# A change to a kernel

A Trainium2 kernel in raw Bass. Each change is traced through the code before it is run; then its result is given, and at the end why.

## The inputs

From the reference program:

~~~python
D_MODEL = 1024
BATCH = 1
SEQ = 512
DEPTH = 1
GRID_W = 64
CTX_LEN = 256
CHUNK = 128
RET_HEADS = 4
RET_DK = 128
RET_DV = 128
ML_HEADS = 4
ML_DH = 128
RET_W = RET_HEADS * RET_DK
RET_VW = RET_HEADS * RET_DV
ML_W = ML_HEADS * ML_DH
N_ML_GATES = 4 * ML_HEADS
FFN_HIDDEN = -((-8 * D_MODEL) // (3 * 256)) * 256
ROPE_BASE = 10000.0
EPS = 1e-6
IN_WIDTHS = (RET_W, RET_W, RET_VW, RET_VW, ML_W, ML_W, ML_W, ML_W, N_ML_GATES, D_MODEL, D_MODEL)
IN_COLS = sum(IN_WIDTHS)
DEPTH_2 = 4
N_MIXERS = 3
N_A = (DEPTH_2 + 2) // 3
N_B = (DEPTH_2 + 1) // 3
N_C = DEPTH_2 // 3
NORM_EPS = 1e-6
Q_BLOCK = 128
NEG_INF = -1e30
MOD_GAIN = 0.5
A_HEADS = 8
A_Q_RANK = 512
A_KV_RANK = 256
A_NOPE = 128
A_ROPE = 64
A_VDIM = 128
A_WIDTH = A_HEADS * A_VDIM
A_IN = A_Q_RANK + A_KV_RANK + A_ROPE + A_WIDTH
B_HEADS = 16
B_KV_HEADS = 4
B_GROUP = B_HEADS // B_KV_HEADS
B_HDIM = 64
B_WINDOW = 128
B_BLOCK = 128
B_WIDTH = B_HEADS * B_HDIM
B_KVW = B_KV_HEADS * B_HDIM
C_WIDTH = D_MODEL
def setup_inputs(seed=0):
    out = dict(first_inputs(seed))
    for name, value in second_inputs(seed + 1).items():
        if name != "x":
            out[name + "_2"] = value
    return out
def setup_inputs(seed=0):
    import zlib
    import numpy as np
    out = dict(_drawn_inputs(seed))
    spreads = {}
    factors = {'norm1_gain': 5.105,
     'norm2_gain': 8.0,
     'g_pre_2': 7.23,
     'g_post_2': 8.0,
     'a_g_q_2': 8.0,
     'a_g_kv_2': 8.0,
     'b_sink_2': 8.0,
     'c_conv_b_2': 5.258,
     'c_f_freq_2': 8.0}
    for name, (base, spread) in spreads.items():
        noise = np.random.default_rng([zlib.crc32(name.encode()), seed]).standard_normal(out[name].shape)
        drawn = base * np.exp(spread * noise) if base else spread * noise
        out[name] = __import__('jax').numpy.asarray(drawn.astype(out[name].dtype))
    for name, factor in factors.items():
        out[name] = (out[name] * factor).astype(out[name].dtype)
    return out
~~~

## The kernel

This version passes the check below. Parts that the changes do not touch are left out, as marked.

~~~python
import math
from collections import deque
from contextlib import ExitStack
import numpy as np
import concourse.bass as bass
from concourse import mybir
F32 = mybir.dt.float32
F32R = mybir.dt.float32r
ALU = mybir.AluOpType
ACT = mybir.ActivationFunctionType
AX = mybir.AxisListType
P = 128
# ... lines 13 to 33 left out
    def up(self, *names, by=1):
        if not self.counted:
            self.n += by
            for x in names:
                self.at[x] = self.n
                if isinstance(x, Place):
                    x.by = self
        return self.sem, by
    def of(self, name):
        return self.sem, self.at[name] if self.counted else self.at.get(name, 0)
# ... lines 44 to 49 left out
    def take(self):
        return Place(*self.free.popleft())
# ... lines 52 to 55 left out
    def drop(self, *places):
        for x in places:
            self.free.append((x.i, x))
class Gate:
    def __init__(self, engine):
        self.engine, self.top = engine, {}
    def wait_ge(self, sem, n):
        if n > self.top.get(sem.name, 0):
            self.top[sem.name] = n
            if self.engine is not None:
                self.engine.wait_ge(sem, n)
# ... lines 67 to 76 left out
def build_program(nc, I, O):
# ... lines 78 to 85 left out
    act = Signal(sem("act_stage_done"))
# ... lines 87 to 110 left out
    onesr = sb([P, P], F32R, name="onesr")
    zeror = sb([P, P], F32R, name="zeror")
    ident = sb([P, P], name="ident")
# ... lines 114 to 116 left out
    TMP = sb([P, NT, T], name="tmp")
# ... lines 118 to 120 left out
    ps = ctx.enter_context(nc.psum_tensor("ps", [P, 8, 512], F32))
# ... lines 122 to 125 left out
    s0 = ExitStack()
# ... lines 127 to 193 left out
    H2 = {1: [sb([P, NX], name="h2", stack=sC) for _ in range(2)], 0: [sb([P, NC_], name="h2c", stack=sC) for _ in range(2)]}
    W3 = [sb([P, 512], name="w3", stack=sC) for _ in range(2)]
    KF0 = sb([P, 4, 2, 2, 256], name="kf", stack=sC)
# ... lines 197 to 212 left out
    def col(name, i=0, n=1, p0=0, p1=P):
        a, _ = CAT[name]
        return cols[p0:p1, a + i:a + i + n]
# ... lines 216 to 223 left out
    banks, tmps = Ring(8), Ring(NT)
    mring, smr = Ring(NM), Ring(4)
    def stage(kind, *args):
        order.append((kind, args))
# ... lines 228 to 333 left out
    def wide_stages(n, nk, rhs, src, groups, evac, off=0, warm=()):
        gs = [Tile(nk, rhs, src, groups, off) for _ in range(n)]
        gs[0].warm = warm
# ... lines 337 to 381 left out
        bk = [banks.take() for _ in cs]
# ... lines 383 to 515 left out
        rs, bk, at = {}, {}, {}
# ... lines 517 to 584 left out
        bk = [banks.take() for _ in range(2)]
# ... lines 586 to 790 left out
    for half in range(2):
# ... lines 792 to 821 left out
        bk = [[banks.take()] for _ in range(2)]
# ... lines 823 to 828 left out
        sx, sc, both = normed(0)
# ... lines 830 to 898 left out
        bk, R = [banks.take()], tmps.take()
# ... lines 900 to 1130 left out
        bank = g.banks[i]
# ... lines 1132 to 1384 left out
    TAB = {1: HHf[:, 0:4096], 0: HHf[:, 4096:5120]}
# ... lines 1386 to 1399 left out
    def hyena(l, before, att_free):
        plain.update(i for i, x in enumerate(tiles) if isinstance(x, tuple) and x[0] in ("long", "short"))
        wt["limit"] = max(plain)
        def network(a, b, free):
# ... lines 1404 to 1408 left out
            stage("sine", a, 1, bk, n, i, j)
# ... lines 1410 to 1416 left out
            stage("sine", a, 2, bk, n, i, j)
            banks.drop(bk)
            tmps.drop(i)
            stage("net_split", a, n, j, free)
            tmps.drop(j)
            yield
        def conv(c):
            def evac(g):
                t = tmps.take()
                stage("conv3", c, g, t)
# ... lines 1427 to 1451 left out
        def spectra(m, following):
# ... lines 1453 to 1464 left out
            for half in range(2):
                for k in range(nt):
                    bk, t = banks.take(), tmps.take()
                    stage("filter", m, half, k, nt, bk, t, p, free)
# ... lines 1469 to 1475 left out
                for b in range(nt // 2):
# ... lines 1477 to 1482 left out
                    stage("kf", m, half, b, nt, seg, bk, kf_, kf_at[m], t, free)
# ... lines 1484 to 1486 left out
            spec[m] = (dve, ("kf", m, 1, nt // 2 - 1))
# ... lines 1488 to 1496 left out
        def convolve(m):
# ... lines 1498 to 1501 left out
            s0 = held[m, 0]
            for o in range(2):
                sl = [tmps.take() for _ in range(1 + seg)]
                stage("fold", m, o, n, s0, sl)
                yield
                for k in range(nt // 2):
                    bk = banks.take()
                    stage("z_turn", m, o, k, n, bk, sl, seg)
# ... lines 1510 to 1512 left out
                ib = [banks.take() for _ in range(1 + seg)]
                for f in range(nt):
                    bk = banks.take()
                    stage("forward", m, o, f, seg, bk)
                    if f:
                        stage("inverse", m, o, f - 1, seg, ib)
                    i, j = tmps.take(), tmps.take()
                    stage("spectrum", m, o, f, seg, bk, i, j, kf_, spec[m], kf_at[m] if o == 1 and f == nt - 1 else None)
                    banks.drop(bk)
                    tmps.drop(i, j)
                    yield
# ... lines 1524 to 1530 stand in the diff
                    kfr[seg].drop(kf_at[m])
                    stage("z_out", l, m, a, n, q, s0)
                    ups[seg].drop(s0)
                load_u(seg)
            yield
        def gate(c):
            def evac(g):
                box["g"] = g
                silu_evac(l, c)(g)
# ... lines 1540 to 1566 left out
        stage("tables_fill", 1)
        stage("tables_fill", 0)
# ... lines 1569 to 1594 left out
    before = mla(0, 0, enter_0, True, start_free)
    before = swa(1, before, tail(0))
    before = hyena(2, before, tail(1))
# ... lines 1598 to 1601 left out
    before = mla(3, 1, enter_3, False, tail(2))
# ... lines 1603 to 1607 left out
    def wait_all(w, *marks):
        for m in marks:
            if m is None:
                continue
            if isinstance(m, Place):
                w.wait_ge(*emptied(m))
            elif isinstance(m, tuple) and isinstance(m[0], Signal):
                w.wait_ge(*m[0].of(m[1]))
            else:
                wait_all(w, *m)
    def fold_at(n, sl, c):
        return TMP[:, sl[c].i, 0:n] if n == NX else TMP[:, sl[0].i, n * c:n * c + n]
    def inv_at(n, ib, c):
        return ps[:, ib[c].i, 0:n] if n == NX else ps[:, ib[0].i, n * c:n * c + n]
    def tensor_program(e, w):
# ... lines 1623 to 1626 left out
        def warm(place, *paced):
            w.wait_ge(*act.of("zeror"))
            w.wait_ge(*emptied(place))
            for mark, n in paced:
                wait_all(w, mark)
                for _ in range(n):
                    e.matmul(ps[:, place.i, :], zeror[:, :], onesr[:, 0:1].broadcast_to([P, 512]), start=True, stop=True)
# ... lines 1634 to 1653 left out
        def gain_sum(bk, j, t):
# ... lines 1655 to 1659 left out
            e.matmul(ps[:, bk.i, 0:NX], COEF[:, 15:16].broadcast_to([P, P]), TMP[:, t.i, NC_:T], start=False, stop=True).then_inc(*pe.up("gain_sum", j))
# ... lines 1661 to 1721 left out
        def ml_cols(bk):
            w.wait_ge(*dve.of("ml_a"))
            w.wait_ge(*pool.of("ident"))
            for tt in range(6):
# ... lines 1726 to 1728 left out
                x = e.transpose(ps[:, p.i, (tt % 4) * P:(tt % 4) * P + P], GT[:, tt * P:tt * P + P], ident[:, :])
                if tt in (3, 5):
                    x.then_inc(*pe.up(("ml_cols", tt // 4)))
        def row(r):
            return ident[:, r:r + 1].broadcast_to([P, P])
# ... lines 1734 to 1754 left out
        def ml_floors(b):
            w.wait_ge(*act.of("ml_floor"))
            w.wait_ge(*emptied(b))
            for j in range(4):
                x = e.transpose(ps[:, b.i, j * P:j * P + P], BC[:, NC_ + j * P:NC_ + j * P + P], ident[:, :])
# ... lines 1760 to 1823 left out
        def turn(u, c, n, b, p):
            w.wait_ge(*emptied(b))
            last = 2 * c + n == len(u["keys"])
            for s in range(2):
                w.wait_ge(*dve.of(("prob", u["l"], u["h"], u["qt"], s)))
                for q in range(n):
                    o = (2 * q + s) * P
                    x = e.transpose(ps[:, b.i, o:o + P], TMP[:, u["t"][s].i, (2 * c + q) * P:(2 * c + q + 1) * P], ident[:, :])
# ... lines 1832 to 1848 left out
            w.wait_ge(*s_fw.of("fw"))
            w.wait_ge(*emptied(bk))
            e.matmul(ps[0:64, bk.i, 0:n], FW[0:33, 0, :], TMP[0:33, z.i, 0:n], start=True, stop=True).then_inc(*pe.up(("net", a, 1), z))
        def net_2(a, n, j, bk):
            w.wait_ge(*act.of(("sine", a, 1)))
            w.wait_ge(*emptied(bk))
            e.matmul(ps[0:64, bk.i, 0:n], FW[:, 1, :], TMP[0:64, j.i, 0:n], start=True, stop=True).then_inc(*pe.up(("net", a, 2), j))
        def filter_(m, half, k, nt, bk, t, p, free):
            seg = 1 - m // 4
# ... lines 1858 to 1864 stand in the diff
            kr_ = kr_of(m)
            for k in range(nt):
                par, k2 = k // (nt // 2), k % (nt // 2)
                L = weights_at(g, k)
                if k2 == 0:
                    w.wait_ge(*emptied(bk[par]))
                x = e.matmul(ps[:, bk[par].i, :], L, kr_[:, 512 * k:512 * k + 512], start=k2 == 0, stop=k2 == nt // 2 - 1)
                if k < nt - 1:
                    done(x, g, k, False)
            x.then_inc(*pe.up(("tab", m, half, b), *[("w", i) for i in ends.get((g, nt - 1), [])]))
        def z_turn(m, o, k, n, bk, sl, seg):
# ... lines 1876 to 1879 left out
            for g in range(2):
                for c in range(2):
                    t = fold_at(n, sl, c)[:, h * g + k * P:h * g + k * P + P]
                    x = e.transpose(ps[:, bk.i, (2 * g + c) * P:(2 * g + c + 1) * P], t, ident[:, :])
# ... lines 1884 to 1897 left out
        def inverse(m, o, f, seg, ib):
# ... lines 1899 to 1901 left out
            w.wait_ge(*s_tab[2 * seg + 1].of(("inv", seg)))
            y = YR[seg][f % 2]
            for c in range(2):
                if f == 0:
                    wait_all(w, ib)
                for g in range(2):
                    first = g == 0 and (seg == 1 or c == 0)
                    last = g == 1 and (seg == 1 or c == 1)
                    x = e.matmul(inv_at(n, ib, c)[:, h * g:h * g + h], y[:, 256 * g + P * c:256 * g + P * c + P], table("inv", seg, g, f, 0, h),
                                 start=f == 0 and first, stop=f == nt - 1 and last)
            x.then_inc(*pe.up(("inv", m, o, f)))
        do = {"shift": shift, "zeros": zeros, "sum_squares": sum_squares, "gain_sum": gain_sum, "plain_sum": plain_sum, "product": product, "tokens": tokens, "r_score": r_score, "r_value": r_value,
              "head_sum": head_sum, "ml_cols": ml_cols, "ml_max": ml_max, "m_score": m_score, "m_value": m_value, "ml_floors": ml_floors, "m_den": m_den, "m_row": m_row,
              "out_sum": out_sum, "score": score, "turn": turn, "value": value, "net_in": net_in, "net_2": net_2, "filter": filter_,
              "tab": tab, "z_turn": z_turn, "forward": forward, "inverse": inverse}
# ... lines 1917 to 1919 left out
    def scalar_program(e, w):
        A = e.activation
        def begin():
# ... lines 1923 to 1929 left out
            A(onesr[:, :], ones[:, :], ACT.Copy)
            A(zeror[:, :], ones[:, :], ACT.Copy, scale=0.0).then_inc(*act.up("zeror"))
# ... lines 1932 to 1957 left out
        def weights(m):
# ... lines 1959 to 1964 left out
            A(WSLOT[i][0], raw[:, m % NR, :], ACT.Copy).then_inc(*whi.up(m))
        def coef1():
            w.wait_ge(*s_cols.of("cols"))
            A(LGT, col("decay", 0, 8), ACT.Abs).then_inc(*act.up("lg0"))
# ... lines 1969 to 1975 left out
        def split(g, b, src, hi, lo, scale, name, place, extra=None):
            wait_all(w, (pe, g), place, extra)
            A(hi, src, ACT.Copy, scale=1.0 if scale is None else scale).then_inc(*act.up(name))
        def rope(g, b, src, cs, cs_mark, scale, swap, j, m, name):
            wait_all(w, (pe, g), m)
            A(TMP[:, m.i, 0:src.shape[1]], src, ACT.Copy).then_inc(*act.up(("rope", name), b))
        def rope_split(m, n, hi, lo, name, free):
            wait_all(w, (dve, ("roped", name)), free)
            A(hi, TMP[:, m.i, 0:n], ACT.Copy).then_inc(*act.up(name))
        def evict(g, b, src, dst, scale, name, place):
            wait_all(w, (pe, g), place)
            A(dst, src, ACT.Copy, scale=scale).then_inc(*act.up(name, b))
        def rope_plain(g, b, src, scale, j, m, dst, name, place):
            wait_all(w, (pe, g), j)
            for d, s, c in SW64:
                x = A(TMP[d:d + c, j.i, 0:NX], src[s:s + c, :], ACT.Copy, scale=scale)
# ... lines 1992 to 2002 left out
        def r_out(h, o):
            wait_all(w, (pe, ("r_value", h, 5)), h0)
            A(F[:, h, 0:NX], ps[:, o.i, :], ACT.Copy).then_inc(*act.up(("r_out", h), o))
# ... lines 2006 to 2018 left out
        def gates(g, bk, t):
            wait_all(w, (pe, g), t)
            for i, (a, b) in enumerate(SEGS):
                A(TMP[:, t.i, a:b], ps[:, bk[i].i, 0:b - a], ACT.Identity, bias=col("gate_b")).then_inc(*act.up(("gates", i), bk[i]))
# ... lines 2023 to 2034 left out
        def ml_max(h, d, b):
# ... lines 2036 to 2042 left out
            A(MBB[:, h % 2, d, :], ps[:, b.i, :], ACT.Copy).then_inc(*act.up(("mb", h, d), b))
# ... lines 2044 to 2060 left out
        def m_row(h, d, b, m):
            w.wait_ge(*pe.of(("m_row", h, d)))
            A(TMP[:, m.i, 0:NX], ps[:, b.i, :], ACT.Copy).then_inc(*act.up(("m_row", h, d), b))
# ... lines 2064 to 2066 left out
        def y_split(h):
# ... lines 2068 to 2070 left out
            A(YP[0][:, h, :], F[:, h, 0:NX], ACT.Copy).then_inc(*act.up(("y", h)))
# ... lines 2072 to 2076 left out
        def merge_split(c, g):
            wait_all(w, (dve, ("merge", c)), (pe, g))
            A(HH[:, c, 0:NX], F[:, c, 0:NX], ACT.Copy, scale=0.5).then_inc(*act.up(("Hm", c)))
# ... lines 2080 to 2082 left out
        def ffn_split(half, jj, t):
# ... lines 2084 to 2086 left out
            A(HB[0][:, jj, :], TMP[:, t.i, 0:NX], ACT.Copy).then_inc(*act.up(("hid", half, jj)))
        def setup2(t):
            w.wait_ge(*pool.of("ident"))
            A(identr[:, :], ident[:, :], ACT.Copy).then_inc(*act.up("identr"))
            w.wait_ge(*s_ptmp[t.i].of("amask"))
            A(MSK2[:, :], TMP[:, t.i, 0:384], ACT.Copy).then_inc(*act.up("setup2", t))
        def cq(l, c, g, free):
            wait_all(w, (pe, g), free)
            for i, ((a, b), p) in enumerate(zip(g.groups, g.banks)):
                A(CQ[:, c, a:b], ps[:, p.i, 0:b - a], ACT.Copy).then_inc(*act.up(("cq", l, c, a), p))
        def rope_raw(g, b, src, m, r, dst, name):
            wait_all(w, (pe, g), r)
            for d, s, c in SW32:
                x = A(TMP[d:d + c, r.i, 0:NX], src[s:s + c, :], ACT.Copy)
            x.then_inc(*act.up(("rot", name)))
        def raw_copy(g, b, src, dst, name):
            wait_all(w, (pe, g), cq_free[name[1]])
            A(dst, src, ACT.Copy).then_inc(*act.up(name, b))
# ... lines 2105 to 2109 left out
        def half(l, k, a, hlast):
            wait_all(w, hlast, (act, ("krc", l)) if k == 6 else None, (dve, ("kr", l) if k == 6 else ("latent", l, k)))
            A(HH[:, k, a:T], CQ[:, k, a:T], ACT.Copy).then_inc(*act.up(("half", l, k)))
# ... lines 2113 to 2122 left out
        def turn(u, c, n, b, p):
            wait_all(w, (pe, ("turn", u["l"], u["h"], u["qt"], c)), p, u["ptfree"])
            A(PT[:, p.i, 0:256 * n], ps[:, b.i, 0:256 * n], ACT.Copy).then_inc(*act.up(("pt", u["l"], u["h"], u["qt"], c), b))
        def stack(g, src, dst, name, free):
            wait_all(w, (pe, g) if g else (dve, ("roped", name)), free)
            for s in range(2):
                x = A(dst[0:64, s, :], src[64 * s:64 * s + 64, :], ACT.Copy)
            x.then_inc(*act.up(name))
        def v_twice(l, g, b, i, free):
            wait_all(w, (pe, g), free)
            for d in range(2):
                out = V4[:, 2 * i:2 * i + 2, :].rearrange("p a (h d c) -> p (a h) d c", h=4, d=2)[:, :, d, :]
                x = A(out, ps[:, b.i, :].rearrange("p (a c) -> p a c", c=64), ACT.Copy)
            x.then_inc(*act.up(("v2", l, 0, i), b))
        def o_split(l, k, a, b, src, att_end):
            wait_all(w, src, att_end)
            A(HH[:, k, a:b], F[:, k, a:b], ACT.Copy).then_inc(*act.up(("o", l, k)))
        def out_take(l, k, a, b, g, j, att_end):
            wait_all(w, (pe, g), (dve, ("o", l, k)))
            for (c0, c1), p in zip(g.groups, g.banks):
                A(F[:, k, c0:c1], ps[:, p.i, 0:c1 - c0], ACT.Copy).then_inc(*act.up(("oc", l, k, c0), p))
# ... lines 2144 to 2147 left out
        def sine(a, n_, bk, n, i, j):
            w.wait_ge(*dve.of(("sine", a, n_)))
            A(TMP[0:64, j.i, 0:n], TMP[0:64, i.i, 0:n], ACT.Sin).then_inc(*act.up(("sine", a, n_), i))
        def net_split(a, n, j, free):
            wait_all(w, (act, ("sine", a, 2)), free)
            for half in range(2):
                for r in range(2):
                    for odd in range(2):
                        x = A(H2[int(a > 0)][half][64 * r:64 * r + 64, odd * (n // 2):(odd + 1) * (n // 2)], TMP[0:64, j.i, odd:n:2],
                              ACT.Copy, scale=1.0 - 2.0 * half * (1 - r))
            x.then_inc(*act.up(("net", a), j))
        def conv3(c, g, t):
            cw, _ = CAT["conv_w"]
            wait_all(w, (pe, g), t)
            for (a, b), p in zip(g.groups, g.banks):
                A(TMP[:, t.i, a:b], ps[:, p.i, 0:b - a], ACT.Identity, scale=cols[:, cw + 24 + c:cw + 25 + c],
                  bias=col("conv_b", c)).then_inc(*act.up(("cv", c, a)))
        def filter_(m, half_, k, nt, bk, t, p, free):
            wait_all(w, (s_del[p.i], m), (s_tc, "tc"), t)
            A(TMP[:, t.i, 0:256], DEL[p.i][:, :], ACT.Exp, scale=TC[:, (2 if m < 4 else 0) + k:(3 if m < 4 else 1) + k]).then_inc(*act.up(("dec", m, half_, k)))
        def kf(m, half_, b, nt, seg, bk, kf_, place, t, free):
            wait_all(w, (pe, ("tab", m, half_, b)), t)
            out, src = TMP[:, t.i, 0:512], ps[:, bk[0].i, :]
            if half_ == 0:
                x = A(out, src, ACT.Copy, scale=0.5 / SEG[seg][1])
            else:
                x = A(out, src, ACT.Identity, scale=col("sig", 1 - seg))
            x.then_inc(*act.up(("ke", m, half_, b)))
        def tables_fill(seg):
# ... lines 2177 to 2179 left out
            for name, nk, nb in (("fwd", h // P, 1), ("inv", 1, h // P)):
                w.wait_ge(*s_tab[2 * seg + (name == "inv")].of((name, seg)))
                for g in range(2):
                    for k in range(nk if name == "fwd" else nb):
                        for odd in range(2):
                            if name == "fwd":
                                dst, src = table(name, seg, g, k, h, n), table(name, seg, 1 - g, k, 0, h)
                            else:
                                dst, src = table(name, seg, g, k + nb, 0, h), table(name, seg, 1 - g, k, 0, h)
# ... lines 2189 to 2194 stand in the diff
        do = {"begin": begin, "square": square, "rstd": rstd, "norm_a": norm_a, "weights": weights, "coef1": coef1, "cond2s": cond2s,
              "split": split, "rope": rope, "rope_split": rope_split, "evict": evict, "rope_plain": rope_plain, "decay": decay, "r_out": r_out,
              "head_sq": head_sq, "head_rstd": head_rstd, "ret_gate": ret_gate, "gates": gates, "ml_logf": ml_logf, "ml_cols": ml_cols, "ml_max": ml_max,
# ... lines 2198 to 2204 stand in the diff
    def vector_program(e, w):
        TT, TS, STT = e.tensor_tensor, e.tensor_scalar, e.scalar_tensor_tensor
        def modulate(buf, c, both, junk_free, last):
            if junk_free:
                w.wait_ge(*dve.of(junk_free))
            x = e.tensor_tensor_reduce(junk[:, :], buf, cb[:, 0, :], 1.0, 0.0, ALU.mult, ALU.add, MODX[:, c:c + 1])
            if not both:
                return x.then_inc(*dve.up(("junk", c), *last))
            x.then_inc(*dve.up(("junk", c)))
            w.wait_ge(*dve.of(("junk", c)))
            return e.tensor_tensor_reduce(buf, buf, cb[:, 1, :], 1.0, 0.0, ALU.mult, ALU.add, MODC[:, c:c + 1]).then_inc(*dve.up(("modc", c), *last))
        def begin():
            w.wait_ge(*act.of("cc"))
            STT(CC[:, 16:32], CC[:, 16:32], 1.0, CC[:, 0:16], ALU.add, ALU.mult).then_inc(*dve.up("cc0"))
            w.wait_ge(*dve.of("cc0"))
            TS(CC[:, 16:32], CC[:, 16:32], 0.5, None, ALU.mult).then_inc(*dve.up("cc"))
            for n in range(4):
# ... lines 2222 to 2224 left out
                STT(t, t, 1.0, c, ALU.add, ALU.mult).then_inc(*dve.up(("cb0", n)))
# ... lines 2226 to 2244 left out
        def cond2s(n, t):
# ... lines 2246 to 2248 left out
            STT(x, x, 1.0, c, ALU.add, ALU.mult).then_inc(*dve.up(("cb2s", n)))
            w.wait_ge(*dve.of(("cb2s", n)))
            TS(c, x, 0.5, None, ALU.mult).then_inc(*dve.up(("cb2", n), t))
        def coef1():
            w.wait_ge(*s_cols.of("cols"))
            w.wait_ge(*pe.of(("shift", 7)))
            pb = ps[:, b_shift.i, 0:16].rearrange("p (k c) -> p k c", c=2)
            TT(MODX[:, 0:8], pb[:, :, 0], cols[:, ba:ba + 8], ALU.add)
            TT(MODC[:, 0:8], pb[:, :, 1], cols[:, ba:ba + 8], ALU.add).then_inc(*dve.up("sh1", b_shift))
# ... lines 2258 to 2261 left out
            STT(COEF[:, 0:8], MODX[:, 8:16], 1.0, col("g1", 0, 8), ALU.add, ALU.mult)
            STT(COEF[:, 8:16], MODC[:, 8:16], 1.0, col("g1", 0, 8), ALU.add, ALU.mult).then_inc(*dve.up("coef1"))
            w.wait_ge(*dve.of("coef1"))
            w.wait_ge(*act.of("lg2"))
            STT(LG, col("decay", 0, 8), 0.0, LGT, ALU.min, ALU.subtract).then_inc(*dve.up("lg"))
        def norm_a(gen, k, src, segs, A_, B_, coef, off, R, rname, hfree, t):
            wait_all(w, src, coef, rname, t)
            for s, (a, b) in enumerate(segs):
                x = STT(TMP[:, t.i, a:b], F[:, k, a:b], A_[s][:, k:k + 1], TMP[:, R.i, a:b], ALU.mult, ALU.mult)
                x.then_inc(*dve.up(("na", gen, k, s)))
        def norm_b(gen, k, segs, B_, off, t, *last):
            for s, (a, b) in enumerate(segs):
                w.wait_ge(*act.of(("hh", gen, k, s)))
                w.wait_ge(*dve.of(("na", gen, k, s)))
                x = STT(HL[:, k, a - off:b - off], TMP[:, t.i, a:b], B_[s][:, k:k + 1], HH[:, k, a - off:b - off].bitcast(F32), ALU.add, ALU.subtract)
                if s == len(segs) - 1:
                    x.then_inc(*dve.up(("H", gen, k), t, *last))
        def weights_lo(m):
# ... lines 2280 to 2283 left out
            TT(lo, raw[:, m % NR, :], hi.bitcast(F32), ALU.subtract).then_inc(*wlo.up(m))
        def split(g, b, src, hi, lo, scale, name, place, extra=None):
            w.wait_ge(*act.of(name))
            if scale is None:
                x = TT(lo, src, hi.bitcast(F32), ALU.subtract)
            else:
                x = STT(lo, src, scale, hi.bitcast(F32), ALU.mult, ALU.subtract)
# ... lines 2291 to 2299 left out
        def rope_split_lo(m, n, hi, lo, name):
            w.wait_ge(*act.of(name))
            TT(lo, TMP[:, m.i, 0:n], hi.bitcast(F32), ALU.subtract).then_inc(*dve.up(name, m))
        def rope_plain(g, b, src, scale, j, m, dst, name, place):
            rot, tm = TMP[:, j.i, 0:NX], TMP[:, m.i, 0:NX]
            wait_all(w, (act, ("rot", name)), (s_cs, "cs"), m)
            STT(tm, src, scale, CS[:, 0, :], ALU.mult, ALU.mult).then_inc(*dve.up(("rope0", name), b))
# ... lines 2307 to 2335 left out
        def head_scale(f, scale, i):
            w.wait_ge(*act.of(("rstd", ("hn", f))))
            STT(F[:, f, 0:NX], F[:, f, 0:NX], scale, TMP[:, i.i, 0:NX], ALU.mult, ALU.mult).then_inc(*dve.up(("hn", f), i))
        def ret_gate(c, g, b, t):
            tm = TMP[:, t.i, 0:NX]
            w.wait_ge(*act.of(("rg", c)))
            STT(tm, tm, 1.0, ps[:, b.i, :], ALU.add, ALU.mult).then_inc(*dve.up(("rg", c), b))
            w.wait_ge(*dve.of(("rg", c)))
            w.wait_ge(*dve.of(("hn", c)))
            STT(F[:, c, 0:NX], tm, 0.5, F[:, c, 0:NX], ALU.mult, ALU.mult).then_inc(*dve.up(("ret_y", c), t))
        def ml_logf(rt, i, lf):
            wait_all(w, (act, "lf2"), lf)
            STT(TMP[:, lf.i, :], TMP[:, rt.i, :], 0.0, TMP[:, i.i, :], ALU.min, ALU.subtract).then_inc(*dve.up("lf", i))
        def scan(out, x, init, o):
            return e.tensor_tensor_scan(out, x, x, init, o, ALU.bypass)
        def both(dst, src, s0, o, name, *more):
            q = 64 + s0
            scan(dst[64:68, 0:NC_][:, ::-1], src[q:q + 4, 0:NC_][:, ::-1], 0.0, o).then_inc(*dve.up(name + "0"))
            scan(dst[0:4, :], src[s0:s0 + 4, :], 0.0, o)
            w.wait_ge(*dve.of(name + "0"))
            scan(dst[64:68, NC_:T][:, ::-1], src[q:q + 4, NC_:T][:, ::-1], dst[64:68, 0:1], o).then_inc(*dve.up(name, *more))
        def ml_scan(rt, lf):
# ... lines 2358 to 2365 left out
            TT(GT[:, :], RAW, BC[:, :], ALU.subtract).then_inc(*dve.up("ml_a", rt))
# ... lines 2367 to 2378 left out
        def m_score(h, t, d, kb, qb, b, m, span):
# ... lines 2380 to 2384 left out
            TS(TMP[:, m.i, dg:dg + P], MBB[:, h % 2, d, dg:dg + P], ac, 0.0, ALU.subtract, ALU.max).then_inc(*dve.up(("md", h, t, d)))
# ... lines 2386 to 2414 left out
        def m_inv(h, b, m):
# ... lines 2416 to 2420 left out
            STT(c, ps[:, b.i, 0:8], -1.0, FCOL[:, h, :, :].rearrange("p d j -> p (d j)"), ALU.mult, ALU.max).then_inc(*dve.up(("m0", h)))
# ... lines 2422 to 2443 left out
        def ml_gate(c, g, b, t):
            w.wait_ge(*act.of(("mo", c)))
            w.wait_ge(*dve.of(("ml_o", c)))
            STT(F[:, 4 + c, 0:NX], TMP[:, t.i, 0:NX], 1.0, F[:, 4 + c, 0:NX], ALU.add, ALU.mult).then_inc(*dve.up(("ml_gate", c), t))
        def y_split(h):
            w.wait_ge(*act.of(("y", h)))
            TT(YP[1][:, h, :], F[:, h, 0:NX], YP[0][:, h, :].bitcast(F32), ALU.subtract).then_inc(*dve.up(("y", h)))
        def merge(c, u, t):
            for i in range(2):
# ... lines 2453 to 2455 left out
                STT(tm, tm, 1.0, ps[:, u[i].banks[0].i, :], ALU.add, ALU.mult).then_inc(*dve.up(("mg", c, i), u[i].banks[0]))
# ... lines 2457 to 2461 left out
        def merge_split(c, g):
            w.wait_ge(*act.of(("Hm", c)))
            w.wait_ge(*dve.of(("merge", c)))
            STT(HL[:, c, 0:NX], F[:, c, 0:NX], 0.5, HH[:, c, 0:NX].bitcast(F32), ALU.mult, ALU.subtract).then_inc(*dve.up(("Hm", c)))
        def residual1(c, g, b, t):
            wait_all(w, (pe, g), (s_ptmp[t.i], ("x0", c)), (dve, ("modsum", "g1")), (dve, ("Hm", c)))
            STT(F[:, c, NC_:T], ps[:, b.i, :], MODX[:, 16 + c:17 + c], TMP[:, t.i, 0:NX], ALU.mult, ALU.add).then_inc(*dve.up(("x1", c), b, t))
        def coef2():
            w.wait_ge(*dve.of(("modsum", "g2")))
            STT(COEF[:, 0:8], MODX[:, 32:40], 1.0, col("g2", 0, 8), ALU.add, ALU.mult).then_inc(*dve.up("coef2"))
        def ffn_gate(half, jj, u, t):
# ... lines 2473 to 2475 left out
            STT(tm, tm, 1.0, ps[:, bg.i, :], ALU.add, ALU.mult).then_inc(*dve.up(("fg", half, jj), bg))
            w.wait_ge(*dve.of(("fg", half, jj)))
            w.wait_ge(*pe.of(u[1]))
            STT(tm, tm, 0.5, ps[:, bu.i, :], ALU.mult, ALU.mult).then_inc(*dve.up(("fu", half, jj), bu))
        def ffn_split(half, jj, t):
            w.wait_ge(*act.of(("hid", half, jj)))
            TT(HB[1][:, jj, :], TMP[:, t.i, 0:NX], HB[0][:, jj, :].bitcast(F32), ALU.subtract).then_inc(*dve.up(("hid", half, jj), t))
        def ffn_out(half, c, g, b):
            wait_all(w, (pe, g), (dve, ("ffn", 0, c) if half else ("x1", c)), (dve, ("H", 1, 7)))
            STT(F[:, c, NC_:T], ps[:, b.i, :], MODX[:, 40 + c:41 + c], F[:, c, NC_:T], ALU.mult, ALU.add).then_inc(*dve.up(("ffn", half, c), b))
        def final_gain(k, R, last):
# ... lines 2487 to 2489 left out
            STT(F[:, k, NC_:T], F[:, k, NC_:T], col("gf", k), TMP[:, R.i, NC_:T], ALU.mult, ALU.mult).then_inc(*dve.up(("xf", k), *last))
        def coef_gain():
            gf, x = col("gf", 0, 8), COEF[:, 8:16]
# ... lines 2493 to 2497 left out
        def square_add(c, sums, t):
# ... lines 2499 to 2506 left out
            else:
                for i in range(2):
                    w.wait_ge(*dve.of(("sqa", i, c - 1)))
                STT(a, x, g, a, ALU.mult, ALU.add).then_inc(*dve.up(("sqa", 0, c)))
                TT(b, b, x, ALU.add).then_inc(*dve.up(("sqa", 1, c), t))
        def setup2(t):
            TS(NSINK[:, :], col("sink", 0, 16), -1.0, None, ALU.mult).then_inc(*dve.up("nsink"))
        def coef_in(l):
            c0, c = 48 + 24 * l, 32 + 32 * l
            w.wait_ge(*dve.of(("modsum", f"sc{l}")))
            STT(COEF[:, c:c + 8], MODX[:, c0 + 8:c0 + 16], 1.0, col("g_pre", 8 * l, 8), ALU.add, ALU.mult)
            STT(COEF[:, c + 8:c + 16], MODC[:, c0 + 8:c0 + 16], 1.0, col("g_pre", 8 * l, 8), ALU.add, ALU.mult).then_inc(*dve.up(("coef_in", l)))
        def coef_out(l):
            c0, c = 48 + 24 * l, 48 + 32 * l
            w.wait_ge(*dve.of(("modsum", f"ga{l}")))
            TT(COEF[:, c:c + 8], MODX[:, c0 + 16:c0 + 24], col("g_post", 8 * l, 8), ALU.mult)
            TT(COEF[:, c + 8:c + 16], MODC[:, c0 + 16:c0 + 24], col("g_post", 8 * l, 8), ALU.mult).then_inc(*dve.up(("coef_out", l)))
        def o_split(l, k, a, b, src, att_end):
            w.wait_ge(*act.of(("o", l, k)))
            wait_all(w, src)
            TT(HL[:, k, a:b], F[:, k, a:b], HH[:, k, a:b].bitcast(F32), ALU.subtract).then_inc(*dve.up(("o", l, k)))
# ... lines 2528 to 2531 left out
        def out_add(l, k, a, b, R, last):
# ... lines 2533 to 2535 left out
            STT(F[:, k, a:b], F[:, k, a:b], COEF[:, c + k:c + k + 1], TMP[:, R.i, a:b], ALU.mult, ALU.mult).then_inc(
# ... lines 2537 to 2548 left out
        def latent(l, k, a, b, gain, R, rid, segs, last):
# ... lines 2550 to 2552 left out
            STT(CQ[:, k, a:b], CQ[:, k, a:b], gain, TMP[:, R.i, a:b], ALU.mult, ALU.mult).then_inc(*dve.up(("latent", l, k), *last))
# ... lines 2554 to 2562 left out
        def half(l, k, a, hlast):
            w.wait_ge(*act.of(("half", l, k)))
            TT(HL[:, k, a:T], CQ[:, k, a:T], HH[:, k, a:T].bitcast(F32), ALU.subtract).then_inc(*dve.up(("half", l, k)))
# ... lines 2566 to 2570 left out
        def bias(u, s, sm):
# ... lines 2572 to 2576 left out
            else:
                sink = NSINK[:, 2 * h:2 * h + 2]
                w.wait_ge(*dve.of("nsink"))
                STT(S_[:, 2 + s:3 + s], S_[:, s:s + 1], -u["scale"], sink[:, s:s + 1], ALU.mult, ALU.min).then_inc(*dve.up(("mx", l, h, qt, s)))
                if s:
                    w.wait_ge(*dve.of(("mx", l, h, qt, 1)))
                    TT(S_[:, 6:8], S_[:, 2:4], sink, ALU.subtract).then_inc(*dve.up(("sk", l, h, qt)))
# ... lines 2584 to 2596 left out
        def stack_lo(src, dst, name, b):
            w.wait_ge(*act.of(name))
            for s in range(2):
                x = TT(dst[64:128, s, :], src[64 * s:64 * s + 64, :], dst[0:64, s, :].bitcast(F32), ALU.subtract)
            x.then_inc(*dve.up(name, b))
        def take(u):
            l, h, q0, n = u["l"], u["h"], u["q0"], u["n"]
            a, p = q0 * P, u["box"]["b"]
            w.wait_ge(*pe.of(("value", l, h, u["qt"], (len(u["keys"]) - 1) // 2)))
            for x, _ in u["segs"]:
                w.wait_ge(*dve.of(("silu", l, h, x)))
            if u["kind"] == "swa":
                for hh in range(2):
                    f = F[64 * hh:64 * hh + 64, h, a:a + n * P].rearrange("p (q c) -> p q c", c=P)
                    o = ps[64 * hh:64 * hh + 64, p.i, 0:256 * n].rearrange("p (q h c) -> p q h c", h=2, c=P)[:, :, hh, :]
                    x = TT(f, f, o, ALU.mult)
            else:
                x = TT(F[:, h, a:a + 256 * n], F[:, h, a:a + 256 * n], ps[:, p.i, 0:256 * n], ALU.mult)
            x.then_inc(*dve.up(("take", l, h, q0), p))
        def sine(a, n_, bk, n, i, j):
            y, k = TMP[0:64, i.i, 0:n], TMP[0:64, j.i, 0:n]
            wait_all(w, (pe, ("net", a, n_)), i, j)
            TS(y, ps[0:64, bk.i, 0:n], col("f_b1" if n_ == 1 else "f_b2", p1=64), col("f_freq", p1=64), ALU.add, ALU.mult).then_inc(*dve.up(("s0", a, n_), bk))
            w.wait_ge(*dve.of(("s0", a, n_)))
# ... lines 2621 to 2623 left out
            for q, c in enumerate((6.28125, 0.0019350051879882812, 3.0199159819e-07)):
                w.wait_ge(*dve.of((f"s{2 + q}", a, n_)))
                STT(y, k, -c, y, ALU.mult, ALU.add).then_inc(*dve.up((f"s{3 + q}", a, n_)))
            w.wait_ge(*dve.of(("s5", a, n_)))
            TS(y, y, 3.1415925, -3.1415925, ALU.min, ALU.max).then_inc(*dve.up(("sine", a, n_)))
        def conv3(c, g, t):
            cw, _ = CAT["conv_w"]
            for (a, b), p in zip(g.groups, g.banks):
                n, tm, pb = b - a, TMP[:, t.i, a:b], ps[:, p.i, :]
                w.wait_ge(*act.of(("cv", c, a)))
                STT(tm[:, 1:n], pb[:, 0:n - 1], cols[:, cw + c:cw + c + 1], tm[:, 1:n], ALU.mult, ALU.add).then_inc(*dve.up(("cw", c, a)))
                w.wait_ge(*dve.of(("cw", c, a)))
                x = STT(tm[:, 0:n - 1], pb[:, 1:n], cols[:, cw + 48 + c:cw + 49 + c], tm[:, 0:n - 1], ALU.mult, ALU.add)
                x.then_inc(*dve.up(("conv3", c, g.groups[0][0]), p))
        def filter_(m, half_, k, nt, bk, t, p, free):
            w.wait_ge(*act.of(("dec", m, half_, k)))
            w.wait_ge(*pe.of(("filter", m, half_, k)))
            wait_all(w, free)
            dec = TMP[:, t.i, 0:256].rearrange("p (o c) -> p o c", o=1).broadcast_to([P, 2, 256])
            x = TT(kr_of(m)[:, 512 * k:512 * k + 512].rearrange("p (o c) -> p o c", o=2), ps[:, bk.i, :].rearrange("p (o c) -> p o c", o=2), dec, ALU.mult)
            x.then_inc(*dve.up(("filt", m, half_, k), bk, t))
        def kf(m, half_, b, nt, seg, bk, kf_, place, t, free):
# ... lines 2646 to 2649 left out
            odd = ps[:, bk[1].i, :].rearrange("p (o c) -> p o c", o=2)
            for i, sign in enumerate((1.0, -1.0)):
                c = (SG[:, 3 - seg:4 - seg] if i else col("sig", 1 - seg)) if half_ else sign * 0.5 / SEG[seg][1]
                x = STT(kf_[:, b + i * (nt // 2), :, half_, :], odd, c, even, ALU.mult, ALU.add)
            x.then_inc(*dve.up(("kf", m, half_, b), *bk, t))
        def fw_in(free):
            wait_all(w, free)
            for i in range(2):
                TS(SG[:, i:i + 1], col("sig"), (1 - 2 * i) * 2.0 * NX, None, ALU.mult)
            TS(SG[:, 2:4], col("sig", 0, 2), -1.0, None, ALU.mult).then_inc(*dve.up("signs"))
        def fold(m, o, n, s, sl):
# ... lines 2661 to 2663 left out
            for g in range(2):
                x = TT(fold_at(n, sl, 0)[:, h * g:h * g + h], u[:, 0:h], u[:, h:n][:, ::-1], (ALU.add, ALU.subtract)[g])
            x.then_inc(*dve.up(("fold", m, o)))
        def spectrum(m, o, f, seg, bk, i, j, kf_, tkf, done):
            k2 = kf_[:, f, o, :, :]
            pb = ps[:, bk.i, :].rearrange("p (a b) -> p a b", a=2)
            m1, m2, y = TMP[:, i.i, 0:512], TMP[:, j.i, 0:512], YR[seg][f % 2]
            wait_all(w, (pe, ("fwd", m, o, f)), tkf, i, j)
            TT(m2.rearrange("p (a b) -> p a b", a=2), pb[:, ::-1, :], k2, ALU.mult).then_inc(*dve.up(("sp2", m, o, f)))
            TT(m1.rearrange("p (a b) -> p a b", a=2), pb, k2, ALU.mult).then_inc(*dve.up(("sp1", m, o, f), bk, *([done] if done else [])))
            if f > 1:
                w.wait_ge(*pe.of(("inv", m, o, f - 2)))
            w.wait_ge(*dve.of(("sp2", m, o, f)))
# ... lines 2677 to 2683 stand in the diff
            w.wait_ge(*dve.of(("fold", m, o)))
# ... lines 2685 to 2698 stand in the diff
                TT(uu[c], uu[c], US[seg][gs.i][:, c, :], ALU.mult).then_inc(*dve.up(("conv", m, o, c), *([gs] if c else [])))
        def z_out(l, m, a, n, q, s0):
            for c in range(2):
                i = 2 * q + c
                w.wait_ge(*dve.of(("conv", m, 1, c)))
                w.wait_ge(*dve.of(("silu", l, i, a)))
                TT(F[:, i, a:a + n], F[:, i, a:a + n], US[1 - m // 4][s0.i][:, c, :], ALU.mult).then_inc(*dve.up(("z_out", m, c), *([s0] if c else [])))
        do = {"begin": begin, "early": early, "mod": mod, "modsum": modsum, "cond2s": cond2s, "coef1": coef1, "norm_a": norm_a,
              "norm_b": norm_b, "weights_lo": weights_lo, "split": split, "rope_add": rope_add, "rope_split_lo": rope_split_lo,
# ... lines 2708 to 2713 left out
              "sine": sine, "conv3": conv3, "filter": filter_, "kf": kf, "fw_in": fw_in, "fold": fold,
              "spectrum": spectrum, "conv_out": conv_out, "z_out": z_out}
# ... lines 2716 to 2718 left out
    def pool_program(e, w):
        def begin():
            e.memset(ones[:, :], 1.0).then_inc(*pool.up("ones"))
            e.memset(ident[:, :], 0.0).then_inc(*pool.up("ident0"))
# ... lines 2723 to 2729 left out
            e.affine_select(out=ident[:, :], in_=ident[:, :], compare_op=ALU.not_equal, fill=1.0, base=0, pattern=[[-1, P]],
                            channel_multiplier=1).then_inc(*pool.up("ident"))
# ... lines 2732 to 2755 left out
        def fw_in(free):
# ... lines 2757 to 2759 left out
            for a, b in SEGS:
                nt, at = (b - a) // P, a // P
                for k in range(nt):
                    odd, k2 = k // (nt // 2), k % (nt // 2)
                    for r in range(2):
                        c = t0 + at + 2 * k2 + r
                        e.dma_start(TC[64 * r:64 * r + 64, at + k:at + k + 1], I["cols"][odd:P:2, c:c + 1], allow_slow_non_contiguous=True).then_inc(*s_tc.up("tc", by=16))
        def conv3_park(c, t, a, b):
            w.wait_ge(*dve.of(("conv3", c, a)))
            e.dma_start(upark[c, :, a:b], TMP[:, t.i, a:b]).then_inc(*s_up[t.i].up(t, *(("up", c, x) for x in (0, NC_) if a <= x < b), by=16))
        def fold(m, o, n, s, sl):
# ... lines 2771 to 2773 left out
            for g in range(2):
                x = e.tensor_tensor(fold_at(n, sl, 1)[:, h * g:h * g + h], u[:, 0:h], u[:, h:n][:, ::-1], (ALU.add, ALU.subtract)[g])
# ... lines 2776 to 2781 left out
    def sync_program(e, w):
# ... lines 2783 to 2796 left out
        def tile_parts(m):
# ... lines 2798 to 2815 left out
            for odd in range(2):
                for r in range(2):
                    for i in range(2):
                        if s[0] == "long":
                            dst = out[64 * r:64 * r + 64, :].rearrange("p (b k f) -> p b k f", b=2, k=4)[:, :, 2 * odd + i, :]
                            src = wall[232 + 2 * s[1] + i][odd:P:2, 512 * r:512 * r + 256].rearrange("p (b f) -> p b f", b=2)
                        else:
                            dst = out[64 * r:64 * r + 64, (2 * i + odd) * P:(2 * i + odd + 1) * P]
                            src = wall[244][odd:P:2, 512 * i + 256 * r:512 * i + 256 * r + P]
# ... lines 2825 to 2848 left out
        def w3_in(m, p, free):
            c0 = 256 * (m % 4)
            wait_all(w, p, free)
            for i in range(2):
                e.dma_start(W3[p.i][64 * i:64 * i + 64, :].rearrange("p (o c) -> p o c", o=2), I["w3"][:, 2 * i:2 * i + 2, c0:c0 + 256]).then_inc(
# ... lines 2854 to 2862 left out
        def tables_in(seg):
# ... lines 2864 to 2866 left out
            fwd, inv = TAB[seg][:, 0:2 * nk * n], TAB[seg][:, 2 * nk * n:4 * nk * n]
            e.dma_start(fwd.rearrange("p (g f) -> p g f", f=n)[:, :, 0:h], I[f"fwd{seg}"].rearrange("p (g f) -> p g f", f=n)[:, :, 0:h]).then_inc(
                *s_tab[2 * seg].up(("fwd", seg), by=16))
            e.dma_start(inv.rearrange("p (g f) -> p g f", g=2)[:, :, 0:nk * h], I[f"inv{seg}"].rearrange("p (g f) -> p g f", g=2)[:, :, 0:nk * h]).then_inc(
                *s_tab[2 * seg + 1].up(("inv", seg), by=16))
# ... lines 2872 to 2899 left out
def constants():
# ... lines 2901 to 2906 left out
    def angles(n_tok, n_freq, step, per):
# ... lines 2908 to 2910 left out
        inv = np.float32(10000.0) ** (-np.arange(0, n_freq * step, step, dtype=np.float32) / np.float32(per))
        ang = np.concatenate([r[:, None] * inv, c[:, None] * inv], -1).T
# ... lines 2913 to 2917 left out
    return {"rel": rel.astype(f), "mask": mask.astype(f), "rope1": table(angles(NX, 32, 1, 32), 1).astype(f),
            **half_tables(1, NX), **half_tables(0, NC_),
            "zt": np.concatenate([network_inputs(NC_), network_inputs(NX)], 1).astype(f),
            "delta": np.broadcast_to(np.abs(np.linspace(math.log(1e-2) / 1.5, math.log(1e-2) / 0.3, D, dtype=f))[None], (P, D)).astype(f),
# ... lines 2922 to 2961 left out
    for half in range(2):
# ... lines 2963 to 3109 left out
~~~

## The check

Each version is built for the chip and then run in the instruction-level simulator with its race detector on. The run must end, and the outputs must be finite and agree with the reference within bounds. A version can fail by a data race, a semaphore race, a deadlock, NaN or inf, wrong values, a read of memory that it has not written, or a refusal by the build. The simulator fills memory that was never written with NaN and refuses most reads of bytes that still belong to an earlier tile.

## Change 1, to the kernel above

~~~diff
--- before.py
+++ after.py
@@ -1524,7 +1524,9 @@
                 stage("inverse", m, o, nt - 1, seg, ib)
                 yield
                 gs = held[m, 1 + o]
-                stage("conv_out", m, o, n, seg, q, s0, gs, ib)
+                t = tmps.take()
+                stage("conv_out", m, o, n, seg, q, s0, gs, ib, t)
+                tmps.drop(t)
                 banks.drop(*ib)
                 ups[seg].drop(gs)
                 if o == 1:
@@ -1858,7 +1860,13 @@
             w.wait_ge(*s_w3[p.i].of(m))
             w.wait_ge(*act.of(("net", SEG[seg][0])))
             w.wait_ge(*emptied(bk))
-            x = e.matmul(ps[:, bk.i, :], H2[seg][half][:, k * P:k * P + P], W3[p.i][:, :], start=True, stop=True)
+            at_zero = half == 0 and k == 0
+            if at_zero:
+                e.matmul(ps[:, bk.i, :], zeror[:, :], onesr[:, 0:1].broadcast_to([P, 512]), start=True, stop=False)
+                for i in range(4):
+                    r = 8 * (i // 2) + 2 * (m % 4) + i % 2
+                    e.matmul(ps[0:1, bk.i, i * P:i * P + P], col("fbias", r), ident[:, :], start=False, stop=False)
+            x = e.matmul(ps[:, bk.i, :], H2[seg][half][:, k * P:k * P + P], W3[p.i][:, :], start=not at_zero, stop=True)
             x.then_inc(*pe.up(("filter", m, half, k), *([p] if half and k == nt - 1 else [])))
         def tab(m, half, b, g, bk, nt):
             w.wait_ge(*dve.of(("filt", m, half, nt - 1)))
@@ -2189,6 +2197,11 @@
                             i = int((g == 1) != (odd == 0))
                             x = A(dst[:, odd:h:2], src[:, odd:h:2], ACT.Identity, scale=SG[:, i:i + 1])
             x.then_inc(*act.up(("tables", seg)))
+        def conv_out(m, o, n, seg, q, s0, gs, ib, t):
+            wait_all(w, (pe, ("inv", m, o, n // P - 1)), t)
+            h = n // 2
+            for c in range(2):
+                A(TMP[:, t.i, h * c:h * c + h], inv_at(n, ib, c)[:, h:n], ACT.Copy).then_inc(*act.up(("odd", m, o, c)))
         def z_turn(m, o, k, n, bk, sl, seg):
             w.wait_ge(*pe.of(("zt", m, o, k)))
             A(ZT[seg][:, 512 * k:512 * k + 512], ps[:, bk.i, :], ACT.Copy).then_inc(*act.up(("z", m, o, k), bk))
@@ -2198,7 +2211,7 @@
               "m_score": m_score, "m_row": m_row, "ml_gate": ml_gate, "y_split": y_split, "merge": merge,
               "merge_split": merge_split, "ffn_gate": ffn_gate, "ffn_split": ffn_split, "setup2": setup2, "cq": cq, "rope_raw": rope_raw,
               "raw_copy": raw_copy, "silu": silu, "half": half, "exp": exp, "turn": turn, "stack": stack, "v_twice": v_twice, "o_split": o_split, "out_take": out_take,
-              "sine": sine, "net_split": net_split, "conv3": conv3, "filter": filter_, "kf": kf, "tables_fill": tables_fill, "z_turn": z_turn}
+              "sine": sine, "net_split": net_split, "conv3": conv3, "filter": filter_, "kf": kf, "tables_fill": tables_fill, "z_turn": z_turn, "conv_out": conv_out}
         for kind, args in order:
             if kind in do:
                 do[kind](*args)
@@ -2677,7 +2690,7 @@
             TT(y[:, 256:512], m2[:, 0:256], m2[:, 256:512], ALU.add).then_inc(*dve.up(("sp3", m, o, f), j))
             w.wait_ge(*dve.of(("sp1", m, o, f)))
             TT(y[:, 0:256], m1[:, 0:256], m1[:, 256:512], ALU.subtract).then_inc(*dve.up(("y", m, o, f), i))
-        def conv_out(m, o, n, seg, q, s0, gs, ib):
+        def conv_out(m, o, n, seg, q, s0, gs, ib, t):
             h, nt = n // 2, n // P
             w.wait_ge(*pe.of(("inv", m, o, nt - 1)))
             w.wait_ge(*pool.of(("fold", m, o)))
@@ -2685,14 +2698,11 @@
             w.wait_ge(*s_u[s0.i + 3 * (1 - seg)].of(("in", s0)))
             uu = [US[seg][s0.i][:, c, :] for c in range(2)]
             for c in range(2):
-                u, pb, fb = uu[c], inv_at(n, ib, c), col("fbias", 8 * o + 2 * q + c)
-                STT(u[:, 0:h], u[:, 0:h], fb, pb[:, 0:h], ALU.mult, ALU.add)
-                STT(u[:, h:n], u[:, h:n], fb, pb[:, 0:h][:, ::-1], ALU.mult, ALU.add).then_inc(*dve.up(("co", m, o, c)))
-            for c in range(2):
                 u, pb = uu[c], inv_at(n, ib, c)
-                w.wait_ge(*dve.of(("co", m, o, c)))
-                TT(u[:, 0:h], u[:, 0:h], pb[:, h:n], ALU.add)
-                TT(u[:, h:n], u[:, h:n], pb[:, h:n][:, ::-1], ALU.subtract).then_inc(*dve.up(("cp", m, o, c), *(ib if c else [])))
+                odd = TMP[:, t.i, h * c:h * c + h]
+                w.wait_ge(*act.of(("odd", m, o, c if seg else 1)))
+                TT(u[:, 0:h], pb[:, 0:h], odd, ALU.add)
+                TT(u[:, h:n], pb[:, 0:h][:, ::-1], odd[:, ::-1], ALU.subtract).then_inc(*dve.up(("cp", m, o, c), *([*ib, t] if c else [])))
             for c in range(2):
                 w.wait_ge(*dve.of(("cp", m, o, c)))
                 w.wait_ge(*s_u[gs.i + 3 * (1 - seg)].of(("in", gs)))
~~~

### Trace

1. Diff in order.
 - Scheduler: takes `t` from `tmps` after the last inverse, passes it to `conv_out`, drops it.
 - PE `filter_`: for half 0, k 0, a zero matmul opens bank `bk`, four M=1 matmuls write `ps[0:1]`, and the old matmul accumulates.
 - ACT: new `conv_out`, copying the upper half of the inverse banks to `TMP[:, t.i]`, signalling `("odd", m, o, c)`; table entry added.
 - DVE `conv_out`: new argument; the `fbias` STT pair and mark `co` go; two TTs per c remain, and `t` is released with `ib`.

2. PE bank state. `zeror[:, :]` is 128x128 and the moving operand is 128x512, so `start=True` clears and sets all four quadrants and all 512 columns, one 2 KiB bank. The product is 0 times 1. Then i=0..3 writes columns 0, 128, 256, 384, each 128 wide, in partition 0, adding onto zero. The bits set over quadrant 0 are already set, and the other partitions hold real zeros. The last matmul has `start=not at_zero`, False, and adds across 128x512. The Trainium skill's PSUM page says a write without first_mm adds where the bit is set, and that matmuls complete in program order. Every addend lands once. For k>0 or half 1, start is True as before.

3. Does the zero matmul precede the bank's release? `w.wait_ge(*emptied(bk))` stands above it. The semaphore increment is on the last matmul, so DVE cannot read a partial bank.

4. Operand readiness on PE. `col("fbias", r)` is [128,1] F32 as weights; `ident` is [128,128] F32, giving a [1,128] output. One PE queue mixes F32R and F32 matmuls, each with matching operands; the pair `zeror`/`onesr` has exactly the form in `warm`. Who orders `cols` before PE? PE waits `act.of(("net", ...))`, which follows ACT `sine` and so DVE `sine`; ACT waited `s_cols` in `coef1`, and act counts are cumulative. `zeror` is an earlier act mark, `ident` was waited in `ml_cols`. All four tensors are created without a short-lived stack where printed; the allocation of `cols` is left out, but `conv_out` read it later than this.

5. Indices. W3 columns are `(o c)` with 256 channels each, c0 = 256*(m%4). Block i=0: o=0, c=0, r=2q. i=1: r=2q+1. i=2: r=8+2q. i=3: r=9+2q. The old code used `8 * o + 2 * q + c`. For m=5, q=1: r=2,3,10,11. The definition of q in `convolve` is left out; `z_out` writes block 2q+c, consistent with m%4.

6. Is partition 0 of tile k=0 the lag zero? `net_split` puts `TMP[0:64, j.i, odd:n:2]` at `odd*(n//2)`, so column 0 is token 0, column 1 token 2. Then `filt` multiplies by exp(DEL*TC). TC row 0, k=0 takes r=0, odd=0, k2=0: the first time value, which the linspace decay form makes 0; its exact column is left out. Factor exp(0)=1, so the bias passes unscaled.

7. Does a bias in half 0 alone reproduce `fb * u`? Half 0 has forward plus backward weights, the even part; half 1 has backward minus forward, the odd part, whose value at lag zero has no effect on a sine transform. The bias travels with every other lag-zero tap through `tab`, the 0.5/n scale, spectrum and inverse, so it adds bias times identity. Both orders o are separate in the kernel layout. Segment 1 and segment 0 each have their own m (m//4), and the branch tests only half and k, so both receive it. The table rows are left out, but scaling is common to the tap already there.

8. Precision. The bias product was plain fp32 and now passes through kr, ZT and YR, with the fp32 rounding of each step. The convolution term is subject to the same rounding. This is a relative loss far below a percent on one term; the bound is not printed. It remains a mild risk.

9. ACT `conv_out`, seg 1: n=512, h=256, banks `ib[0]`, `ib[1]`. ACT c=0 copies ib[0][256:512] to TMP 0:256, c=1 copies ib[1] to TMP 256:512. Can DVE read ib[0] while ACT reads the same bank? DVE c=0 waits `("odd", m, o, 0)`; ACT is then on ib[1]. DVE c=1 waits odd 1. No shared bank in time. Seg 0: n=256, h=128, one bank, c=0 at columns 0:256, c=1 at 256:512. Here DVE on c=0 would collide with ACT on c=1, but `c if seg else 1` makes it wait for both. The Trainium skill's PSUM page makes read against read a collision too, and this conditional closes it.

10. Is PE finished? ACT waits `("inv", m, o, n // P - 1)`: 3 for n=512, 1 for n=256, matching `f=nt-1`. PE's next work uses banks not in `ib`, since `ib` is dropped after the stage and released by DVE `cp` at c=1, after both odd waits. ACT's reads are therefore covered.

11. Slot `t`. ACT waits `t` emptied before the first copy. DVE reads all of it by c=1 and releases it there, on in-order DVE. Width 512 is within T=768. Can the ring be empty? Each spectrum step takes two tmps without a yield between; this takes one after those return, and `sl` appears already in the left-out release. Later FIFO rotation only changes slot numbers; per-slot DMA semaphores still follow the slot's own predecessor. No stage waits on a later one, since `t`'s previous holder is marked earlier in `order`.

12. DVE arithmetic. Old lower half: u*fb + E + O; new: E + O with fb inside. Old upper: u*fb + rev(E) - rev(O); new: `pb[:, 0:h][:, ::-1]` minus `odd[:, ::-1]`. Same signs. Each TT has one PSUM and one SBUF input, which is legal.

13. Removed waits. `co` ordered a same-engine read after write of u; u is no longer read by the TTs. Overwriting u still follows both fold waits and the `s_u` load wait. The gate multiply still waits `cp`. All `do` signatures match: nine arguments on both engines.

14. Weighing: the riskiest new access is the ACT/DVE pair on the shared seg 0 bank, closed by `c if seg else 1`. Second is accumulation after the M=1 writes, closed by the full-bank zero matmul. The remaining doubt is numeric: rounding of the bias path and the hidden time column. A pass is expected.

Verdict before the run: it passes the check (chance of passing: 83 in 100).

### Result

The version passed the check.

## Why change 1 passed

A near version failed with a data race:

~~~text
PsumBankConflict: PSUM bank conflict (core 0): DVE READ(ps) and the earlier Activation READ(ps) both use PSUM bank 2, partitions 0-31, and nothing orders them: the earlier instruction is Activation instruction #1431 and engine DVE is only synchronized with Activation instructions through #1430.
Prior Instruction I-4388 : ACT Activation out=[dt.float32@tmp_16_set+3968:[[4608, 128], [1, 128]]] in=[dt.float32@ps_set+1408:[[4096, 128], [1, 128]], 0, 1, 0] func=ActivationFunctionType.Copy  update:S[act_stage_done]++1
[cut]
~~~

From that version to this one:

~~~diff
--- before.py
+++ after.py
@@ -2701,5 +2701,5 @@
                 u, pb = uu[c], inv_at(n, ib, c)
                 odd = TMP[:, t.i, h * c:h * c + h]
-                w.wait_ge(*act.of(("odd", m, o, c)))
+                w.wait_ge(*act.of(("odd", m, o, c if seg else 1)))
                 TT(u[:, 0:h], pb[:, 0:h], odd, ALU.add)
                 TT(u[:, h:n], pb[:, 0:h][:, ::-1], odd[:, ::-1], ALU.subtract).then_inc(*dve.up(("cp", m, o, c), *([*ib, t] if c else [])))
~~~

The riskiest spot is the segment-0 call of `conv_out`. There `inv_at` returns `ps[:, ib[0].i, n * c:n * c + n]`, so both channels share one PSUM bank: with n=256, c=0 holds columns 0 to 255 and c=1 holds 256 to 511. ACT copies the upper half of each channel while DVE reads the lower half of the same bank. `w.wait_ge(*act.of(("odd", m, o, c if seg else 1)))` makes DVE wait for both copies before its first read. In segment 1 each channel has its own bank, so waiting for copy c is enough.

The near version waited for `("odd", m, o, c)` in both segments. Its message fits c=1 in segment 0: input offset 1408 is 1024 + 384, so bank 2, column 384 = 256 + 128; output offset 3968 is 5 * 768 + 128, so slot 5, `h * c` = 128. That is `Activation instruction #1431`, while DVE was synchronised only through #1430, likely the c=0 copy. The message names only a DVE READ, likely the first TT of c=0. The deciding rule, stated by the message and by the Trainium skill's PSUM page, is that two engines reading one bank in the same quadrant collide, even at disjoint columns.

On a chip. No chip run of this version is shown, and a pass in the simulator leaves that open.

The trace in hindsight. The forecast was right. Step 9 decided it: it found the shared segment-0 bank, the read-against-read collision and the conditional that closes it, which the near version's run confirms.

Step 6 has one unprinted reason: "the first time value, which the linspace decay form makes 0". The printed linspace builds `"delta"`, the decay rates; the time column read into `TC` is not printed, so the factor 1 at lag zero was a guess.

Step 5 rested on the unprinted q, step 7 on unprinted table rows, and step 11 on an unseen release of `sl` and on per-slot semaphores whose set-up is not printed. The pass settles, for the simulator, the slot supply, the bias index and its scale within the bounds, and the rounding doubt of step 8. The trace named no second fault.

To carry over. When a change adds a reader of PSUM on another engine, map each access to bank and quadrant for every segment size, and check that the semaphore value waited for covers every access of the other engine to that bank, not just the copy consumed next.
